# Level masks given their own buffers and built at kernel start; decay-row fetch issued one head ahead; decay work and row-sum steps reordered in the heads

A Trainium2 kernel in raw Bass, reviewed for correctness before it was run.

## The reference

~~~python
import jax, jax.numpy as jnp
from jax import lax
import numpy as np
D_MODEL = 2048
BATCH = 1
SEQ = 512
DEPTH = 1
HEAD_DIM = 128
GDN_HEADS = 8
GDN_WIDTH = GDN_HEADS * HEAD_DIM
GDN_CONV = 4
GDN_CHUNK = 64
MOBA_HEADS = 8
MOBA_WIDTH = MOBA_HEADS * HEAD_DIM
MOBA_BLOCK = 256
MOBA_TOPK = 3
MOBA_QCHUNK = 32
ROPE_THETA = 10000.0
EPS = 1e-6
N_BRANCH = 2
SPLIT_SIZES = [3 * GDN_WIDTH, GDN_WIDTH, GDN_HEADS, GDN_HEADS,
               3 * MOBA_WIDTH, MOBA_WIDTH, N_BRANCH * D_MODEL]
SPLIT_POINTS = [int(s) for s in np.cumsum(SPLIT_SIZES)[:-1]]
IN_COLS = int(sum(SPLIT_SIZES))
kernel_name = "hybrid_gdn_moba_gated_merge"
def rms_norm(x, w):
    xf = x.astype(jnp.float32)
    y = xf * lax.rsqrt(jnp.mean(xf * xf, axis=-1, keepdims=True) + EPS) * w.astype(jnp.float32)
    return y.astype(x.dtype)
def l2_norm(x):
    xf = x.astype(jnp.float32)
    return xf * lax.rsqrt(jnp.sum(xf * xf, axis=-1, keepdims=True) + EPS)
def causal_depthwise_conv(x, w):
    k_width, ch = w.shape
    return lax.conv_general_dilated(
        x, w[:, None, :].astype(x.dtype), window_strides=(1,), padding=[(k_width - 1, 0)],
        dimension_numbers=("NWC", "WIO", "NWC"), feature_group_count=ch)
def rope(x):
    t_len, d = x.shape[1], x.shape[3]
    inv_freq = ROPE_THETA ** (-jnp.arange(0, d, 2, dtype=jnp.float32) / d)
    ang = jnp.arange(t_len, dtype=jnp.float32)[:, None] * inv_freq[None, :]
    cos = jnp.cos(ang)[None, :, None, :]
    sin = jnp.sin(ang)[None, :, None, :]
    xf = x.astype(jnp.float32)
    x1, x2 = xf[..., : d // 2], xf[..., d // 2:]
    return jnp.concatenate([x1 * cos - x2 * sin, x2 * cos + x1 * sin], axis=-1).astype(x.dtype)
def gated_delta_rule(q, k, v, g, beta):
    b_sz, t_len, n_h, d_k = q.shape
    d_v = v.shape[-1]
    c = GDN_CHUNK
    n_c = t_len // c
    def to_chunks(t):
        return t.astype(jnp.float32).reshape(b_sz, n_c, c, n_h, -1).transpose(1, 0, 3, 2, 4)
    q = to_chunks(q) * (d_k ** -0.5)
    k = to_chunks(k)
    v = to_chunks(v)
    g = g.astype(jnp.float32).reshape(b_sz, n_c, c, n_h).transpose(1, 0, 3, 2)
    beta = beta.astype(jnp.float32).reshape(b_sz, n_c, c, n_h).transpose(1, 0, 3, 2)
    cum_g = jnp.cumsum(g, axis=-1)
    causal = jnp.tril(jnp.ones((c, c), dtype=bool))
    strict = jnp.tril(jnp.ones((c, c), dtype=bool), k=-1)
    decay_mat = jnp.exp(jnp.where(causal, cum_g[..., :, None] - cum_g[..., None, :], -jnp.inf))
    kk = jnp.einsum("nbhid,nbhjd->nbhij", k, k)
    a_mat = jnp.where(strict, beta[..., :, None] * kk * decay_mat, 0.0)
    eye = jnp.eye(c, dtype=jnp.float32)
    rhs = jnp.concatenate([v * beta[..., None], k * (beta * jnp.exp(cum_g))[..., None]], axis=-1)
    sol = lax.linalg.triangular_solve(eye + a_mat, rhs, left_side=True, lower=True,
                                      unit_diagonal=True)
    u, w = sol[..., :d_v], sol[..., d_v:]
    qk = jnp.einsum("nbhid,nbhjd->nbhij", q, k) * decay_mat
    q_dec = q * jnp.exp(cum_g)[..., None]
    k_dec = k * jnp.exp(cum_g[..., -1:] - cum_g)[..., None]
    g_last = jnp.exp(cum_g[..., -1])
    def step(state, xs):
        q_c, k_c, u_c, w_c, qk_c, gl_c = xs
        v_new = u_c - jnp.einsum("bhcd,bhde->bhce", w_c, state)
        o_c = jnp.einsum("bhcd,bhde->bhce", q_c, state) + jnp.einsum("bhij,bhje->bhie", qk_c, v_new)
        state = state * gl_c[..., None, None] + jnp.einsum("bhcd,bhce->bhde", k_c, v_new)
        return state, o_c
    s0 = jnp.zeros((b_sz, n_h, d_k, d_v), jnp.float32)
    _, o = lax.scan(step, s0, (q_dec, k_dec, u, w, qk, g_last))
    return o.transpose(1, 0, 3, 2, 4).reshape(b_sz, t_len, n_h, d_v)
def moba_attention(q, k, v):
    b_sz, t_len, n_h, d = q.shape
    bs = MOBA_BLOCK
    n_blk = -(-t_len // bs)
    pad = n_blk * bs - t_len
    n_sel = max(1, min(MOBA_TOPK, n_blk - 1))
    qc = MOBA_QCHUNK
    n_qc = t_len // qc
    scale = d ** -0.5
    q = q.transpose(0, 2, 1, 3)
    k = jnp.pad(k.transpose(0, 2, 1, 3), ((0, 0), (0, 0), (0, pad), (0, 0)))
    v = jnp.pad(v.transpose(0, 2, 1, 3), ((0, 0), (0, 0), (0, pad), (0, 0)))
    k_blocks = k.reshape(b_sz, n_h, n_blk, bs, d)
    v_blocks = v.reshape(b_sz, n_h, n_blk, bs, d)
    k_mean = jnp.mean(k_blocks.astype(jnp.float32), axis=3)
    q_blk = jnp.arange(t_len) // bs
    gate = jnp.einsum("bhtd,bhnd->bhtn", q.astype(jnp.float32), k_mean)
    gate = jnp.where(jnp.arange(n_blk)[None, :] < q_blk[:, None], gate, -jnp.inf)
    _, sel = lax.top_k(gate, n_sel)
    bi = jnp.arange(b_sz)[:, None, None, None]
    hi = jnp.arange(n_h)[None, :, None, None]
    def attend(args):
        q_c, sel_c, start = args
        pos = start + jnp.arange(qc)
        blk = start // bs
        k_own = lax.dynamic_slice_in_dim(k, blk * bs, bs, axis=2)
        v_own = lax.dynamic_slice_in_dim(v, blk * bs, bs, axis=2)
        s_own = jnp.einsum("bhqd,bhkd->bhqk", q_c, k_own).astype(jnp.float32) * scale
        s_own = jnp.where((blk * bs + jnp.arange(bs))[None, :] <= pos[:, None], s_own, -jnp.inf)
        k_sel = k_blocks[bi, hi, sel_c]
        v_sel = v_blocks[bi, hi, sel_c]
        s_sel = jnp.einsum("bhqd,bhqnkd->bhqnk", q_c, k_sel).astype(jnp.float32) * scale
        valid = jnp.arange(n_sel) < blk
        s_sel = jnp.where(valid[None, None, None, :, None], s_sel, -jnp.inf)
        s_sel = s_sel.reshape(b_sz, n_h, qc, n_sel * bs)
        p = jax.nn.softmax(jnp.concatenate([s_sel, s_own], axis=-1), axis=-1)
        p_sel = p[..., : n_sel * bs].reshape(b_sz, n_h, qc, n_sel, bs).astype(v.dtype)
        p_own = p[..., n_sel * bs:].astype(v.dtype)
        return (jnp.einsum("bhqnk,bhqnkd->bhqd", p_sel, v_sel)
                + jnp.einsum("bhqk,bhkd->bhqd", p_own, v_own))
    q_chunks = q.reshape(b_sz, n_h, n_qc, qc, d).transpose(2, 0, 1, 3, 4)
    sel_chunks = sel.reshape(b_sz, n_h, n_qc, qc, n_sel).transpose(2, 0, 1, 3, 4)
    starts = jnp.arange(n_qc, dtype=jnp.int32) * qc
    o = lax.map(attend, (q_chunks, sel_chunks, starts))
    return o.transpose(1, 0, 3, 2, 4).reshape(b_sz, t_len, n_h, d)
def setup_inputs(seed: int = 0) -> dict:
    key = jax.random.key(seed)
    ks = jax.random.split(key, 14)
    f32 = jnp.float32
    x = jax.random.normal(ks[0], (BATCH, SEQ, D_MODEL), f32)
    norm_w = 1.0 + 0.02 * jax.random.normal(ks[1], (DEPTH, D_MODEL), f32)
    w_in = jax.random.normal(ks[2], (DEPTH, D_MODEL, IN_COLS), f32) * D_MODEL ** -0.5
    gdn_conv_w = jax.random.normal(ks[3], (DEPTH, GDN_CONV, 3 * GDN_WIDTH), f32) * GDN_CONV ** -0.5
    gdn_a_log = jnp.log(jax.random.uniform(ks[4], (DEPTH, GDN_HEADS), f32, 1.0, 16.0))
    dt = jnp.exp(jax.random.uniform(ks[5], (DEPTH, GDN_HEADS), f32, np.log(1e-3), np.log(1e-1)))
    gdn_dt_bias = dt + jnp.log(-jnp.expm1(-dt))
    gdn_norm_w = 1.0 + 0.02 * jax.random.normal(ks[6], (DEPTH, HEAD_DIM), f32)
    moba_q_norm_w = 1.0 + 0.02 * jax.random.normal(ks[7], (DEPTH, HEAD_DIM), f32)
    moba_k_norm_w = 1.0 + 0.02 * jax.random.normal(ks[8], (DEPTH, HEAD_DIM), f32)
    w_out_gdn = jax.random.normal(ks[9], (DEPTH, GDN_WIDTH, D_MODEL), f32) * GDN_WIDTH ** -0.5
    w_out_moba = jax.random.normal(ks[10], (DEPTH, MOBA_WIDTH, D_MODEL), f32) * MOBA_WIDTH ** -0.5
    w_o = jax.random.normal(ks[11], (DEPTH, D_MODEL, D_MODEL), f32) * D_MODEL ** -0.5
    return {"x": x, "norm_w": norm_w, "w_in": w_in, "gdn_conv_w": gdn_conv_w,
            "gdn_a_log": gdn_a_log, "gdn_dt_bias": gdn_dt_bias, "gdn_norm_w": gdn_norm_w,
            "moba_q_norm_w": moba_q_norm_w, "moba_k_norm_w": moba_k_norm_w,
            "w_out_gdn": w_out_gdn, "w_out_moba": w_out_moba, "w_o": w_o}
def reference(x, norm_w, w_in, gdn_conv_w, gdn_a_log, gdn_dt_bias, gdn_norm_w,
              moba_q_norm_w, moba_k_norm_w, w_out_gdn, w_out_moba, w_o):
    b_sz, t_len, _ = x.shape
    for l in range(DEPTH):
        h = rms_norm(x, norm_w[l])
        proj = jnp.einsum("btd,dc->btc", h, w_in[l])
        gdn_qkv, gdn_z, gdn_b, gdn_a, moba_qkv, moba_z, gates = jnp.split(proj, SPLIT_POINTS, axis=-1)
        qkv = jax.nn.silu(causal_depthwise_conv(gdn_qkv, gdn_conv_w[l]))
        qa, ka, va = jnp.split(qkv, 3, axis=-1)
        qa = l2_norm(qa.reshape(b_sz, t_len, GDN_HEADS, HEAD_DIM))
        ka = l2_norm(ka.reshape(b_sz, t_len, GDN_HEADS, HEAD_DIM))
        va = va.reshape(b_sz, t_len, GDN_HEADS, HEAD_DIM)
        beta = jax.nn.sigmoid(gdn_b.astype(jnp.float32))
        g = -jnp.exp(gdn_a_log[l].astype(jnp.float32)) * jax.nn.softplus(
            gdn_a.astype(jnp.float32) + gdn_dt_bias[l].astype(jnp.float32))
        oa = gated_delta_rule(qa, ka, va, g, beta)
        oa = rms_norm(oa, gdn_norm_w[l]).astype(x.dtype)
        oa = oa.reshape(b_sz, t_len, GDN_WIDTH) * jax.nn.silu(gdn_z)
        y_gdn = jnp.einsum("btc,cd->btd", oa, w_out_gdn[l])
        qb, kb, vb = jnp.split(moba_qkv, 3, axis=-1)
        qb = rope(rms_norm(qb.reshape(b_sz, t_len, MOBA_HEADS, HEAD_DIM), moba_q_norm_w[l]))
        kb = rope(rms_norm(kb.reshape(b_sz, t_len, MOBA_HEADS, HEAD_DIM), moba_k_norm_w[l]))
        vb = vb.reshape(b_sz, t_len, MOBA_HEADS, HEAD_DIM)
        ob = moba_attention(qb, kb, vb).reshape(b_sz, t_len, MOBA_WIDTH) * jax.nn.silu(moba_z)
        y_moba = jnp.einsum("btc,cd->btd", ob, w_out_moba[l])
        g_gdn, g_moba = jnp.split(gates, N_BRANCH, axis=-1)
        merged = jax.nn.sigmoid(g_gdn) * y_gdn + jax.nn.sigmoid(g_moba) * y_moba
        x = x + jnp.einsum("btd,de->bte", merged, w_o[l])
    return x
_drawn_inputs = setup_inputs
def setup_inputs(seed=0):
    import zlib
    import numpy as np
    out = dict(_drawn_inputs(seed))
    spreads = {}
    factors = {'norm_w': 5.157, 'gdn_norm_w': 8.0, 'moba_q_norm_w': 8.0, 'moba_k_norm_w': 8.0}
    for name, (base, spread) in spreads.items():
        noise = np.random.default_rng([zlib.crc32(name.encode()), seed]).standard_normal(out[name].shape)
        drawn = base * np.exp(spread * noise) if base else spread * noise
        out[name] = __import__('jax').numpy.asarray(drawn.astype(out[name].dtype))
    for name, factor in factors.items():
        out[name] = (out[name] * factor).astype(out[name].dtype)
    return out
~~~

## The kernel before

This version passed the check below.

Parts that the change does not touch are left out, as marked.

~~~python
from contextlib import ExitStack
import numpy as np
import concourse.bass as bass
from concourse import mybir
F32 = mybir.dt.float32
F32R = mybir.dt.float32r
ALU = mybir.AluOpType
ACT = mybir.ActivationFunctionType
AX_X = mybir.AxisListType.X
P = 128
D = 2048
T = 512
NT = T // P
KT = D // P
H = 8
W = H * P
EPS = 1e-6
NEG = -1e30
LEAST = -43.0
COL_GDN = 0
COL_BETA = 4 * W
COL_MOBA = COL_BETA + 2 * H
COL_GATE = COL_MOBA + 4 * W
IN_COLS = COL_GATE + 2 * D
SCALE = float(P) ** -0.5
LNSCALE = float(np.log(SCALE))
STRIPES = (("gk", COL_GDN + W), ("gq", COL_GDN), ("gv", COL_GDN + 2 * W), ("gz", COL_GDN + 3 * W),
           ("bk", COL_MOBA + W), ("bq", COL_MOBA), ("bv", COL_MOBA + 2 * W), ("bz", COL_MOBA + 3 * W))
NW = len(STRIPES)
N1 = NW * H
BA_G = 11
X_SPLIT = 3 * D // 4
HALF = T // 2
COLS = 512
UK = 2
UNIT = UK * COLS
RINGS = 4
SLOT_A, SLOT_B, SLOT_C = range(3)
NP = 7
P11, P12, PS1, PS2, PS4, PS3, P22 = range(NP)
PAIR = (0, 1, 2, 0, 2, 0, 1)
FRESH = (True, True, True, False, False, False, True)
G_QUADS, Y_QUADS, W_QUADS = 4, 4, 2
Y0, YB, W0 = G_QUADS, G_QUADS + 2, G_QUADS + Y_QUADS
NQ = W0 + W_QUADS
BLOCK_ROW, BLOCK_COL = (0, 0, 1, 1), (0, 1, 1, 0)
BLOCK_ROLE = (0, 2, 1, 3)
COPY_ROLE = {0: 0, 2: 1, 3: 2, 5: 3}
BLOCK_PRODUCT = (P12, PS4, PS3, P22)
LEAD = RINGS
def ku(q):
    return 2 if Y0 <= q < W0 else 4
FIRST_ORDER = (P11, P12, PS1, PS2, PS4, PS3, P22)
ORDER = (P11, PS1, PS2, P12, PS4, PS3, P22)
# ... lines 55 to 88 left out
N_UNITS = sum(NP * ku(q) for q in range(NQ))
OWN, OF_A, OF_B, OF_MERGED = range(4)
STEP_AT = {(OF_A, PS1): 11, (OF_A, PS2): 12, (OF_A, PS4): 13, (OF_A, PS3): 14,
           (OF_B, PS1): 15, (OF_B, PS2): 16, (OF_B, PS4): 17, (OF_B, PS3): 18,
           (OF_MERGED, PS1): 20, (OF_MERGED, PS3): 21, (OF_MERGED, PS2): 22, (OF_MERGED, PS4): 23}
PART_FREE = (dict(zip((P11, P12, PS1, PS2, PS4, PS3, P22),
# ... lines 95 to 99 left out
HI_AT = {unit(3, PS4, 0): (OF_A, P11), unit(3, PS3, 0): (OF_A, PS1), unit(3, PS3, 1): (OF_A, PS2),
# ... lines 101 to 105 left out
BRANCH_AT = {unit(3, PS4, 1): ((OF_A, P11, "lo"),), unit(3, PS4, 3): ((OF_A, PS1, "sum"), (OF_A, PS2, "sum")),
# ... lines 107 to 117 left out
TURN, CAUGHT_UP = 4, 8
(C_ID, C_TRIU, C_DMASK, C_CMASK, C_STRICT, C_M16, C_L32, C_L64) = range(8)
NCONST = 8
LEVELS = (4, 8, 16, 32, 64)
NL = len(LEVELS)
PAIRED = P // 2
(HC_G, HC_CG, HC_B, HC_NB, HC_NBE, HC_KD, HC_GL) = range(7)
NHC = 7
RING = 4
R_CONV, R_GW, R_QW, R_KW = 0, 96, 97, 98
SEMS = """
# ... lines 129 to 145 left out
def hybrid_layer(nc, x, norm_w, w_in, gdn_conv_w, gdn_a_log, gdn_dt_bias, gdn_norm_w, moba_q_norm_w,
# ... lines 147 to 153 left out
    o_dram = nc.dram_tensor("branch_outputs", (2 * H, P, T), F32, kind="Internal").ap()
    cg_dram = nc.dram_tensor("decay_rows", (H, 2, T), F32, kind="Internal").ap()
    g_dram = nc.dram_tensor("gates", (G_QUADS, 4, P, 2 * COLS), F32, kind="Internal").ap()
    own_dram = nc.dram_tensor("row_sums", (4, P, 8, HALF), F32, kind="Internal").ap()
    m_dram = nc.dram_tensor("branch_a", (2, 4, P, 2 * COLS), F32, kind="Internal").ap()
    ctx = ExitStack()
    with ctx:
        def sb(name, shape, dt=F32, at=ctx):
            return at.enter_context(nc.sbuf_tensor(name, shape, dt))
        s = {n: ctx.enter_context(nc.semaphore(n)) for n in SEMS}
        bank = [ctx.enter_context(nc.psum_tensor(f"bank{i}", [P, 512], F32)) for i in range(8)]
        PJ = bank[0:2]
# ... lines 166 to 180 left out
        E = [sb(f"e_block{i}", [P, 2, COLS], at=late) for i in range(3)]
# ... lines 182 to 238 left out
        kr = sb("k_rope", [P, T], at=area)
        qr = sb("q_rope", [P, T], at=area)
        pt, pt_r = sb_both("pt", [P, 4, T], area)
        bv = sb("bv", [P, T], at=area)
        pr1 = sb("probs1", [P, T], at=area)
        vT = sb("vT", [P, T], at=area)
        stat = sb("softmax_stats", [P, 4, NT], at=area)
        cst = sb("cst", [P, NCONST - 1, P], at=area)
        rows2 = sb("decay_rows2", [P, 2, T], at=area)
        area.close()
        def plane(c):
            return cst[:, c - 1, :]
        triu = plane(C_TRIU)
        cos, sin = cossin[:, 0, :], cossin[:, 1, :]
        cg_row, nb_row = rows2[:, 0, :], rows2[:, 1, :]
        Eg, Yt = w2_, w2_
        dTb, L2 = w0_, w0_
        XTt = w1_
        Ud, vn = w3_, w3_
        Ld, o1 = w4_, w4_
        masked4 = plane(C_STRICT)
        steps = plane(C_L64)
        probs = [bv, pr1]
        dest = {"gk": rawc["gk"][:, 4:], "gq": rawc["gq"][:, 4:], "gv": rawc["gv"][:, 4:], "gz": zA[:],
                "bk": pt[:, 0, :], "bq": pt[:, 1, :], "bv": bv[:], "bz": zB[:]}
        def tile4(t):
            return slice(t * P, (t + 1) * P)
        def tile4h(t):
            return slice(t * P, t * P + P // 2), slice(t * P + P // 2, (t + 1) * P)
        def half_of(ap, b, which):
            return ap[:].rearrange("p (n s b) -> p n s b", s=2, b=b)[:, :, which, :]
        def half_tile(ap, t, b, which):
            return ap[:, tile4(t)].rearrange("p (n s b) -> p n s b", s=2, b=b)[:, :, which, :]
        def compact(ap, rows):
            return ap[:rows, :NT * PAIRED]
        def paired(k):
            at = plane((C_M16, C_L32)[k // 2])
            return at[:, (k % 2) * PAIRED:(k % 2 + 1) * PAIRED]
        def corner(ap, half):
            return q4(ap)[:P // 2, :, half * P // 2:(half + 1) * P // 2]
        def q4(ap):
            return ap[:].rearrange("p (t c) -> p t c", t=NT)
        def over(ap):
            return ap.unsqueeze(1).broadcast_to([P, NT, P])
        def hcb(kind):
            return hcol[:, kind, :].unsqueeze(2).broadcast_to([P, NT, P])
        def sums(i, which):
# ... lines 286 to 357 left out
        e_stored = (s["e_stored0"], s["e_stored1"], s["e_stored2"], s["e_stored3"])
        acc = (s["acc0"], s["acc1"], s["acc2"], s["acc3"])
        gate_loaded = (s["gate_loaded0"], s["gate_loaded1"])
        program = ctx.enter_context(nc.Block())
        @program.sync
        def _(sp):
            x_loaded = (s["x_loaded0"], s["x_loaded1"], s["x_loaded2"], s["x_loaded3"])
            def load_x(t):
                sp.dma_start(xt[:, t, :], xs[t * P:(t + 1) * P, :]).then_inc(x_loaded[t], 16)
            load_x(0)
            sp.dma_start(nw[:], norm_w.broadcast_to([P, D])).then_inc(s["nw_loaded"], 16)
            sp.dma_start(ident[:], consts[:, C_ID, :]).then_inc(s["ident_loaded"], 16)
            load_x(1)
            load_x(2)
            sp.dma_start(w16[:], w_in3[:, :, COL_BETA:COL_BETA + 2 * H]).then_inc(s["w16_loaded"], 16)
            load_x(3)
            loaded = (s["raw_loaded0"], s["raw_loaded1"], s["raw_loaded2"], s["raw_loaded3"])
            def slot_free(n):
                sp.wait_ge(s["win_done"], n - RING + 1)
            def load(n, slot, src):
                sp.dma_start(raw[slot][:].rearrange("p (k c) -> p k c", k=src.shape[1]), src)\
# ... lines 379 to 388 left out
            for row, src in ((R_CONV, gdn_conv_w[0].rearrange("j (c p) -> (j c) p", p=P)),
                             (R_GW, gdn_norm_w), (R_QW, moba_q_norm_w), (R_KW, moba_k_norm_w)):
                sp.dma_start(rows[row:row + src.shape[0], :], src).then_inc(s["rows_loaded"], 16)
            sp.dma_start(alog, gdn_a_log.broadcast_to([P, H])).then_inc(s["rows_loaded"], 16)
            sp.dma_start(dtb, gdn_dt_bias.broadcast_to([P, H])).then_inc(s["rows_loaded"], 16)
            load(1, 1, w_in3[:, :, STRIPES[1][1]:STRIPES[1][1] + P])
            sp.dma_start(cst[:], consts[:, C_ID + 1:, :]).then_inc(s["consts"], 16)
            for w in range(2, RING):
                load(w, w, w_in3[:, :, STRIPES[w][1]:STRIPES[w][1] + P])
# ... lines 398 to 487 left out
            def load_own(i, dst, sem):
                sp.wait_ge(s["own_stored"], 16 * 4)
                sp.dma_start(dst, own_dram[i]).then_inc(sem, 16)
            load_11(0)
# ... lines 492 to 504 left out
        def _(pool):
# ... lines 506 to 509 left out
            for t in range(NT):
                part = xt[:, t, X_SPLIT:]
                pool.wait_ge(s["x_rstd"], 3 * t + 3)
                pool.tensor_scalar(part, part, rsx[:, t:t + 1], None, ALU.mult).then_inc(s["x_scaled_b"], 1)
                pool.wait_ge(s["x_scaled_b"], 2 * t + 1)
                pool.tensor_tensor(part, part, nw[:, X_SPLIT:], ALU.mult).then_inc(s["x_scaled_b"], 1)
            pool.wait_ge(s["ba_mm"], 1)
            for k in ("gk", "gq", "gv"):
                pool.memset(rawc[k][:, 0:4], 0.0).then_inc(s["sets"], 1)
            def decay_row(h):
                pool.wait_ge(s["cg_eg"], h)
                pool.wait_ge(s["cg_arg"], 3 * h)
                pool.wait_ge(s["cg_dts"], 4 * h)
                pool.dma_start(rows2[:], cg_dram[bass.ds(h, 1), :, :].broadcast_to([P, 2, T])).then_inc(s["cg_rows"], 16)
            def decay_parts(h):
                pool.wait_ge(s["cg_dl"], h + 1)
                pool.tensor_tensor(q4(dL), q4(dL), hcb(HC_NB), ALU.mult).then_inc(s["cg_dts"], 1)
                pool.wait_ge(s["masks"], 2 * NL - 1)
                pool.wait_ge(s["Ud"], h)
                pool.wait_ge(s["n2_mm"], h)
                pool.tensor_tensor(q4(dTb), q4(dT), over(masked4), ALU.mult).then_inc(s["cg_dts"], 1)
                pool.wait_ge(s["Ld"], h)
                pool.wait_ge(s["cg_dts"], 4 * h + 1)
                pool.tensor_tensor(q4(dLm), q4(dL), over(masked4), ALU.mult).then_inc(s["cg_dts"], 1)
                if not (isinstance(h, int) and h == 0):
                    pool.wait_ge(s["cg_rows"], 16 * (NT + h))
                pool.wait_ge(s["cg_dts"], 4 * h + 2)
                pool.tensor_tensor(dTb[:], dTb[:], nb_row, ALU.mult).then_inc(s["cg_dts"], 1)
            def head(h, p):
                if p is not None:
                    decay_row(h)
                decay_parts(h)
                if h is last:
                    store_own(0)
                if p is not None:
                    pool.wait_ge(s["ob"], h)
                    pool.dma_start(o_dram[bass.ds(p + H, 1)].rearrange("o p t -> p (o t)"), pr1[:])\
                        .then_inc(s["ob_out"], 16)
                if h is last:
                    store_own(1)
                    store_own(2)
                    store_own(3)
                pool.wait_ge(s["rope_loaded"], 16)
                for c, r in ((0, kr), (1, qr)):
                    pool.wait_ge(s["b_n"], 2 * h + c + 1)
                    pool.wait_ge(s["s_mm"], 4 * h)
                    pool.tensor_tensor(r[:], pt[:, c, :], cos, ALU.mult).then_inc(s["b_cos"], 1)
                pool.wait_ge(s["o_2"], h + 1)
                pool.dma_start(o_dram[bass.ds(h, 1)].rearrange("o p t -> p (o t)"), o1[:]).then_inc(s["o_out"], 16)
            last = H - 1
            def store_own(i):
                pool.wait_ge(s["a_step"], (3, 5, 7, 10)[i])
                pool.dma_start(own_dram[i], own).then_inc(s["own_stored"], 16)
            pool.wait_ge(s["hc_set"], 2 + NHC + 2)
            for t in range(NT):
                pool.dma_start(cg_dram[:, :, tile4(t)], cg_rows[t * H:(t + 1) * H, :, :]).then_inc(s["cg_rows"], 16)
            head(0, None)
            pool.wait_ge(s["cg_rows"], 16 * NT)
            with pool.Fori(1, H - 1) as i:
                head(i, i - 1)
            head(last, last - 1)
            pool.wait_ge(s["ob"], H)
            pool.dma_start(o_dram[2 * H - 1], pr1[:]).then_inc(s["ob_out"], 16)
            def add_22(q, j):
                pool.wait_ge(s["op_lo"], unit(q, PS1, j) + 1)
                pool.dma_start(ops[:, SLOT_A, j, :].rearrange("p (k c) -> p k c", k=UK), right(q, 1, 1, j),
                               accum_op=ALU.add).then_inc(acc[j], 16)
            def finish_block(q, i):
                e = flat(block(q, i))
# ... lines 579 to 584 left out
                elif q < W0:
# ... lines 586 to 589 left out
                    if b > 0:
                        pool.wait_ge(s["part_added"], 16 * b)
                    pool.dma_start(e, m_dram[q - YB, k], accum_op=ALU.add).then_inc(s["part_added"], 16)
                else:
                    pool.wait_ge(s["c_add"], 2 * (4 * q + i) + 2)
                    pool.wait_ge(s["stage_a"], 48)
                    pool.dma_start(token_block(outs, q, i), block(q, i)[:], accum_op=ALU.add).then_inc(e_stored[i], 16)
            for q in range(NQ):
                if q == W0:
# ... lines 599 to 613 left out
        def _(pe):
            def products(slot, k0, k1):
# ... lines 616 to 623 left out
                if k1 == KT:
                    mm.then_inc(s["win_done"], 1)
            def products_half(slot, half):
                tok = slice(half * T // 2, (half + 1) * T // 2)
                for k in range(KT):
# ... lines 629 to 644 left out
            def turn(ps, src):
                for t in range(NT):
                    mm = pe.transpose(ps[:, tile4(t)], src[:, tile4(t)], ident[:])
                return mm
            def cgrow(h):
                pe.wait_ge(s["hcol"], h + 1)
                for t in range(NT):
# ... lines 652 to 667 left out
            def kk(h):
                pe.wait_ge(s["cg_eg"], h + 1)
                four(G2, cv["gk"], cv["gk"]).then_inc(s["kk_mm"], 1)
            def qk(h):
# ... lines 672 to 687 left out
            def ma(h, k):
# ... lines 689 to 692 left out
                elif k < NL - 1:
                    pe.wait_ge(s["X"], NL * h + k)
                if k == NL - 1:
                    for t in range(NT):
# ... lines 697 to 709 left out
            def mb(h, k):
                if k < NL - 1:
                    pe.wait_ge(s["Y"], NL * h + k + 1)
                    pe.wait_ge(s["XT"], NL * h + k + 1)
                if k == NL - 1:
# ... lines 715 to 1021 left out
        def _(act):
# ... lines 1023 to 1037 left out
            def evac(h, w):
# ... lines 1039 to 1051 left out
                act.activation(dest[name], PJ[w % 2][:], ACT.Copy).then_inc(s["win_evac"], 1)
            def cgrow(h):
                first = isinstance(h, int) and h == 0
                if first:
                    act.wait_ge(s["cgrow_mm"], 1)
                    act.activation(nb_row, G1[:], ACT.Copy)
                    act.wait_ge(s["cg_arg"], 1)
                else:
                    act.wait_ge(s["cg_rows"], 16 * (NT + h))
                    act.wait_ge(s["mb_mm"], NL * h)
                act.activation(Eg[:], G2[:] if first else cg_row, ACT.Exp).then_inc(s["cg_eg"], 1)
                act.wait_ge(s["cg_arg"], 3 * h + 2)
                act.activation(dT[:], dT[:], ACT.Exp).then_inc(s["cg_dt"], 1)
                act.wait_ge(s["cg_arg"], 3 * h + 3)
                act.activation(dL[:], dL[:], ACT.Exp, scale=-1.0).then_inc(s["cg_dl"], 1)
            def silu(h, c):
                act.wait_ge(s["clampd"], 3 * h + c + 1)
# ... lines 1069 to 1091 left out
            def ma(h, k):
                act.wait_ge(s["ma_mm"], NL * h + k + 1)
                if k == NL - 1:
                    act.activation(corner(Yt, 1), corner(G0, 1), ACT.Copy).then_inc(s["Y"], 1)
                else:
                    m = P - LEVELS[k]
                    act.activation(q4(XTt)[:m, :, :m], q4(G1)[:m, :, :m], ACT.Copy).then_inc(s["XT"], 1)
            def vnew(h, t):
                act.wait_ge(s["vn_mm"], 4 * h + t + 1)
                act.activation(vn[:, tile4(t)], G1[:, :P], ACT.Copy).then_inc(s["vn"], 1)
            def gnorm_sq(h):
                act.wait_ge(s["o_mm"], 4 * h + 4)
# ... lines 1104 to 1140 left out
            def pTc(h, t):
                act.wait_ge(s["pT_mm"], 4 * h + t + 1)
                act.activation(pt[:, 0:t + 1, tile4(t)],
                               A2[:, :(t + 1) * P].rearrange("p (k c) -> p k c", c=P), ACT.Copy).then_inc(s["pT"], 1)
            def split_next(i, w):
                c = w + 1
                split(i * NW + c, c % RING, i * (NW // RING) + (c // RING + 1))
            def head(h, p):
                if p is not None:
                    evac(p, NW - 1)
                    split_next(h, 0)
                    cgrow(h)
                if p is not None:
                    softmax(p, 0)
                    zsig(p, 1)
                    softmax(p, 1)
                    pTc(p, 0)
                    softmax(p, 2)
                    pTc(p, 1)
                    softmax(p, 3)
                    evac(h, 0)
# ... lines 1162 to 1266 left out
            def op_hi(n):
                q, p, j = place(n)
                if n < LEAD:
                    act.wait_ge(s["ma_mm"], NL * H)
                else:
                    act.wait_ge(s["pe_unit"], n - LEAD + 1)
# ... lines 1273 to 1419 left out
        def _(dve):
# ... lines 1421 to 1458 left out
            def sq_lo(h, c):
                k = ("gk", "gq")[c]
                dve.wait_ge(s["sq_hi"], 2 * h + c + 1)
                dve.tensor_tensor(rawc_r[k][:, 4:], rawc[k][:, 4:], onorm_r[:].bitcast(F32), ALU.subtract).then_inc(s["sq_lo"], 1)
            def norm(h, c):
                name = ("gk", "gq")[c]
                dve.wait_ge(s["rn"], 2 * h + c + 1)
                dve.tensor_tensor(cv[name][:], cv[name][:], rawc[name][:, 4:], ALU.mult).then_inc(s["norm"], 1)
            def kT(h):
                dve.wait_ge(s["kT_mm"], h + 1)
                dve.wait_ge(s["st_mm"], 3 * h)
                dve.tensor_tensor(q4(kdec), q4(G0), hcb(HC_KD), ALU.mult).then_inc(s["kdec"], 1)
            def kk(h):
                dve.wait_ge(s["kk_mm"], h + 1)
                dve.wait_ge(s["cg_dts"], 4 * h + 4)
                dve.wait_ge(s["o_mm"], 4 * h)
                dve.tensor_tensor(Ud[:], G2[:], dTb[:], ALU.mult).then_inc(s["Ud"], 1)
                dve.wait_ge(s["o_out"], 16 * h)
                dve.tensor_tensor(Ld[:], G2[:], dLm[:], ALU.mult).then_inc(s["Ld"], 1)
            def kk_rest(h):
                dve.wait_ge(s["Ud"], h + 1)
                dve.wait_ge(s["vn_mm"], 4 * h)
                dve.tensor_tensor(q4(xa), q4(Ud), over(ident[:]), ALU.add).then_inc(s["X1"], 1)
                dve.wait_ge(s["ma_mm"], NL * h)
                dve.tensor_tensor(Ln[:], G2[:], dL[:], ALU.mult).then_inc(s["Ln"], 1)
            def qk(h):
                dve.wait_ge(s["cg_dt"], h + 1)
                dve.wait_ge(s["qk_mm"], h + 1)
                dve.tensor_tensor(qkT[:], G1[:], dT[:], ALU.mult).then_inc(s["qkd"], 1)
                dve.wait_ge(s["cg_eg"], h + 1)
                dve.wait_ge(s["norm"], 2 * h + 2)
                dve.tensor_tensor(qdec[:], cv["gq"][:], Eg[:], ALU.mult).then_inc(s["qdec"], 1)
            def n2(h):
                dve.wait_ge(s["n2_mm"], h + 1)
                dve.wait_ge(s["X1"], h + 1)
                dve.tensor_tensor(xa[:], G2[:], xa[:], ALU.add).then_inc(s["X2"], 1)
            def vTs(h):
                dve.wait_ge(s["vT_mm"], h + 1)
                dve.tensor_tensor(q4(vb), q4(G1), hcb(HC_B), ALU.mult).then_inc(s["vb"], 1)
            def ma(h, k):
                dve.wait_ge(s["ma_mm"], NL * h + k + 1)
                if k == NL - 1:
                    dve.tensor_copy(corner(XTt, 0), corner(G1, 0)).then_inc(s["XT"], 1)
                else:
# ... lines 1503 to 1507 left out
                    pairs = paired(k)[:m].unsqueeze(1).broadcast_to([m, NT, PAIRED])
                    dve.tensor_tensor(y, g, pairs, ALU.mult).then_inc(s["Y"], 1)
            def mb(h, k):
                dve.wait_ge(s["mb_mm"], NL * h + k + 1)
                if k == 0:
                    dve.wait_ge(s["X2"], h + 1)
                else:
                    dve.wait_ge(s["X"], NL * h + k)
                if k == NL - 1:
                    x, g = corner(xa, 1), corner(G2, 1)
                else:
                    b, m = LEVELS[k], P - LEVELS[k]
                    x = half_of(xa, b, 1)[:m]
                    g = compact(G2, m).rearrange("p (n b) -> p n b", b=b)
                dve.tensor_tensor(x, g, x, ALU.add).then_inc(s["X"], 1)
            def kS(h, t):
                dve.wait_ge(s["ks_mm"], 3 * h + t)
                dve.wait_ge(s["vb"], h + 1)
                dve.scalar_tensor_tensor(vb[:, tile4(t)], G1[:, :P], hcol[:, HC_NBE, t:t + 1], vb[:, tile4(t)],
                                         ALU.mult, ALU.add).then_inc(s["vbk"], 1)
            def state(h, t):
                dve.wait_ge(s["st_mm"], 3 * h + t + 1)
                if t == 0:
                    dve.tensor_copy(st[0][:], G2[:, :P]).then_inc(s["st"], 1)
                else:
                    dve.wait_ge(s["st"], 3 * h + t)
                    dve.scalar_tensor_tensor(st[t % 2][:], st[(t - 1) % 2][:], hcol[:, HC_GL, t:t + 1], G2[:, :P],
                                             ALU.mult, ALU.add).then_inc(s["st"], 1)
            def o_lo_(h):
                dve.wait_ge(s["o_hi"], h + 1)
                dve.tensor_tensor(onorm_r[:], onorm[:], w1_r[:].bitcast(F32), ALU.subtract).then_inc(s["o_lo"], 1)
            def gnorm(h):
                dve.wait_ge(s["o_rn"], h + 1)
# ... lines 1541 to 1545 left out
            def zclamp(h, b):
                dve.wait_ge(s["win_evac"], h * NW + (4, 8)[b])
                dve.tensor_scalar(zt[:], (zA, zB)[b][:], LEAST, None, ALU.max).then_inc(s["zclamp"], 1)
            def zmul(h, b):
                z = (zA, zB)[b]
# ... lines 1551 to 1556 left out
            def b_norm(h, c):
# ... lines 1558 to 1571 left out
                dve.wait_ge(s["b_cos"], 2 * h + c + 1)
                dve.tensor_tensor(r[:], r[:], pt[:, 3, :], ALU.add).then_inc(s["b_rope"], 1)
            def bvTs(h):
                dve.wait_ge(s["bvT_mm"], h + 1)
                dve.wait_ge(s["pv_mm"], h)
                dve.tensor_copy(vT[:], A2[:]).then_inc(s["bvT"], 1)
            def softmax_max(h, t):
# ... lines 1579 to 1582 left out
                dve.wait_ge(s["s_mask"], 4 * h + t + 1)
                dve.tensor_reduce(stat[:, 0, t:t + 1], ps[:, :(t + 1) * P], AX_X, ALU.max).then_inc(s["s_max"], 1)
                dve.wait_ge(s["s_max"], 4 * h + t + 1)
                dve.tensor_scalar(stat[:, 1, t:t + 1], stat[:, 0, t:t + 1], -SCALE, None, ALU.mult)\
# ... lines 1587 to 1595 left out
                dve.wait_ge(s["zs"], 2 * h + 2)
                dve.tensor_tensor(pr1[:], A0[:], zB[:], ALU.mult).then_inc(s["ob"], 1)
            def head(h, p):
                n = h * NW
                if p is None:
                    decays()
                    dve.wait_ge(s["sets"], 7)
                    conv(h, 0)
                    cumulated()
                    level_masks()
                    split(n + 2, 2)
                    silu(h, 0)
                    head_columns()
                    columns(h)
                    sq_lo(h, 0)
                    cgrow(h)
                    dve.wait_ge(s["ba_mm"], 4)
                    dve.tensor_copy(cg_rows[:, 0, :], A2[:NT * H, P:2 * P]).then_inc(s["hc_set"], 1)
                    dve.tensor_scalar(cg_rows[:, 1, :], A2[:NT * H, 2 * P:3 * P], -1.0, None, ALU.mult)\
                        .then_inc(s["hc_set"], 1)
                else:
                    columns(h)
                    if h is last:
                        own_step(1)
                        own_step(2)
                    split(n + 1, 1)
                    cgrow(h)
                    softmax_max(p, 0)
                    zclamp(p, 1)
                    softmax_max(p, 1)
                    softmax_norm(p, 0)
                    zmul(p, 1)
                    softmax_max(p, 2)
                    softmax_norm(p, 1)
                    if h is last:
                        own_step(3)
# ... lines 1632 to 1659 left out
                ma(h, 1)
                conv(h, 2)
                mb(h, 1)
                if h is last:
                    own_step(7)
                ma(h, 2)
                silu(h, 2)
                mb(h, 2)
                if h is last:
                    own_step(8)
                split(n + 5, 1)
                ma(h, 3)
                zclamp(h, 0)
                if h is last:
                    own_step(9)
                mb(h, 3)
                if h is last:
                    own_step(10)
                vTs(h)
                zmul(h, 0)
                ma(h, 4)
                mb(h, 4)
                split(n + 6, 2)
                b_lo(h, 0)
                state(h, 0)
                kS(h, 1)
                b_norm(h, 0)
                state(h, 1)
                kS(h, 2)
                state(h, 2)
                split(n + 7, 3)
                b_lo(h, 1)
                kS(h, 3)
                o_lo_(h)
                b_norm(h, 1)
                gnorm(h)
                if h is last:
                    op_lo(0)
                else:
                    split(n + 8, 0)
                bvTs(h)
            last = H - 1
            dve.wait_ge(s["nw_loaded"], 16)
            def x_scale(t):
                dve.wait_ge(s["x_rstd"], 3 * t + 3)
                dve.scalar_tensor_tensor(xt[:, t, :X_SPLIT], xt[:, t, :X_SPLIT], rsx[:, t:t + 1],
                                         nw[:, :X_SPLIT], ALU.mult, ALU.mult).then_inc(s["x_scaled_a"], 1)
            def x_lo(t):
                for q in range(4):
                    dve.wait_ge(s["x_hi"], 4 * t + q + 1)
                    dve.tensor_tensor(h_lo[:, 4 * q:4 * q + 4, tile4(t)], q4((G0, G1, G2, A0)[q]),
                                      h_hi[:, 4 * q:4 * q + 4, tile4(t)].bitcast(F32), ALU.subtract)\
# ... lines 1712 to 1717 left out
            dve.wait_ge(s["w16_hi"], 1)
            dve.tensor_tensor(w16s[:, :, 1, :], w16[:], w16s[:, :, 0, :].bitcast(F32), ALU.subtract).then_inc(s["w16_lo"], 1)
            x_scale(3)
            x_lo(2)
# ... lines 1722 to 1727 left out
            def decays():
                dve.wait_ge(s["ba_mm"], 2)
                dve.wait_ge(s["rows_loaded"], 96)
                parts = A0[:, :NT * 4 * H].rearrange("p (t b c) -> p t b c", t=NT, b=2)
                dve.tensor_copy(ab, parts[:, :, 0, :]).then_inc(s["hc_set"], 1)
                dve.wait_ge(s["hc_set"], 1)
                dve.tensor_tensor(ab, ab, parts[:, :, 1, :], ALU.add).then_inc(s["hc_set"], 1)
                dve.wait_ge(s["hc_set"], 2)
                dve.tensor_scalar(ba[:, 0], ab[:, :, 0:H], LEAST, None, ALU.max).then_inc(s["ba_step"], 1)
                dve.tensor_tensor(ba[:, 1], ab[:, :, H:2 * H], dtb.unsqueeze(1).broadcast_to([P, NT, H]), ALU.add)\
                    .then_inc(s["ba_step"], 1)
# ... lines 1739 to 1743 left out
                                         ALU.mult, ALU.mult).then_inc(s["ba_step"], 1)
            def cumulated():
                dve.wait_ge(s["ba_mm"], 3)
                cg = A2[:, :NT * H].rearrange("p (t h) -> p t h", t=NT)
                gl = A2[:, NT * H:2 * NT * H].rearrange("p (t h) -> p t h", t=NT)
                dve.tensor_copy(ba[:, 1], cg).then_inc(s["ba_step"], 1)
                dve.tensor_copy(ba[:, 2], gl).then_inc(s["ba_step"], 1)
                dve.wait_ge(s["ba_step"], 13)
                dve.tensor_tensor(ba[:, 3], ba[:, 2], ba[:, 1], ALU.subtract).then_inc(s["ba_step"], 1)
            def level_masks():
                dve.wait_ge(s["consts"], 16)
                at, sums_of = 0, {}
                for k, b in enumerate(LEVELS[:NL - 1]):
                    sums_of[b] = steps[:, at:at + P // b]
                    at += P // b
                    dve.tensor_reduce(sums_of[b], ident[:].rearrange("p (n b) -> p n b", b=b), AX_X, ALU.max)\
                        .then_inc(s["masks"], 1)
                dve.wait_ge(s["masks"], NL - 1)
                b = LEVELS[0]
                dve.tensor_tensor(masked4.rearrange("p (n b) -> p n b", b=b),
                                  sums_of[b].unsqueeze(2).broadcast_to([P, P // b, b]),
                                  ident[:].rearrange("p (n b) -> p n b", b=b), ALU.subtract).then_inc(s["masks"], 1)
                for k, b in enumerate(LEVELS[:NL - 1]):
                    dve.tensor_copy(paired(k).rearrange("p (n b) -> p n b", b=b),
                                    sums_of[b].rearrange("p (n s) -> p n s", s=2)[:, :, 0].unsqueeze(2)
                                    .broadcast_to([P, PAIRED // b, b])).then_inc(s["masks"], 1)
                dve.wait_ge(s["masks"], 2 * NL - 1)
            def head_columns():
                dve.wait_ge(s["ba_step"], 17)
                dve.tensor_tensor(ba[:, 4], ba[:, 4], ba[:, 0], ALU.mult).then_inc(s["ba_step"], 1)
                dve.wait_ge(s["ba_step"], 18)
                for kind, b in ((HC_G, 5), (HC_CG, 1), (HC_B, 0), (HC_KD, 3), (HC_GL, 2)):
                    dve.tensor_copy(hc[:, :, kind, :], ba[:, b].rearrange("p t h -> p h t")).then_inc(s["hc_set"], 1)
                for kind, b in ((HC_NB, 0), (HC_NBE, 4)):
                    dve.tensor_scalar(hc[:, :, kind, :], ba[:, b].rearrange("p t h -> p h t"), -1.0, None, ALU.mult)\
                        .then_inc(s["hc_set"], 1)
                dve.wait_ge(s["hc_set"], 2 + NHC)
            a11h, a11l = region(h_hi, 0, 0).bitcast(F32), region(h_lo, 0, 0).bitcast(F32)
            a12h, a12l = region(h_hi, 1, 0).bitcast(F32), region(h_lo, 1, 0).bitcast(F32)
            a21h, a21l = region(h_hi, 0, 1).bitcast(F32), region(h_lo, 0, 1).bitcast(F32)
            a22h, a22l = region(h_hi, 1, 1).bitcast(F32), region(h_lo, 1, 1).bitcast(F32)
            def a_step(n, dst, a, b, op):
                dve.wait_ge(s["a_step"], n - 1)
                dve.tensor_tensor(dst, a, b, op).then_inc(s["a_step"], 1)
            def own_step(n):
                if n == 1:
                    dve.tensor_tensor(own, a21h, a22h, ALU.add).then_inc(s["a_step"], 1)
                elif n == 2:
                    a_step(2, own, own, a21l, ALU.add)
                elif n == 3:
                    a_step(3, own, own, a22l, ALU.add)
                elif n == 4:
                    dve.wait_ge(s["own_stored"], 16)
                    a_step(4, own, own, a11h, ALU.subtract)
                elif n == 5:
                    a_step(5, own, own, a11l, ALU.subtract)
                elif n == 6:
                    dve.wait_ge(s["own_stored"], 32)
                    a_step(6, own, own, a12h, ALU.subtract)
                elif n == 7:
                    a_step(7, own, own, a12l, ALU.subtract)
                elif n == 8:
                    dve.wait_ge(s["own_stored"], 48)
                    a_step(8, own, a21h, a11h, ALU.subtract)
                elif n == 9:
                    a_step(9, own, own, a21l, ALU.add)
                else:
                    a_step(10, own, own, a11l, ALU.subtract)
            head(0, None)
            with dve.Fori(1, H - 1) as i:
                head(i, i - 1)
            def op_lo(n):
                q, p, j = place(n)
                dve.wait_ge(s["op_hi"], n + 1)
                if n < 2:
                    dve.wait_ge(s["mb_mm"], NL * H)
                elif n < RINGS:
                    dve.wait_ge(s["o_mm"], 4 * H)
                dve.tensor_tensor(ring_lo[:, n % RINGS, :], operand(q, p, j),
                                  ring_hi[:, n % RINGS, :].bitcast(F32), ALU.subtract).then_inc(s["op_lo"], 1)
            head(last, last - 1)
            def block_add(q, i):
# ... lines 1826 to 1828 left out
                for t in range(2):
                    ps = bank[2 * PAIR[p] + t]
                    if i == 1:
                        dve.tensor_tensor(e[:, t, :], e[:, t, :], ps[:], ALU.subtract).then_inc(s["c_add"], 1)
                    else:
                        dve.tensor_tensor(e[:, t, :], ps[:], e[:, t, :], ALU.subtract if i == 2 else ALU.add)\
# ... lines 1835 to 1837 left out
                if q < Y0:
                    dve.tensor_scalar(flat(e), flat(e), LEAST, None, ALU.max).then_inc(s["g_clamp"], 1)
                elif q < W0:
                    b = 4 * (q - Y0) + i
                    dve.wait_ge(gate_loaded[b % 2], 16 * (b // 2 + 1))
                    dve.tensor_tensor(flat(e), flat(e), gate_tile(b), ALU.mult).then_inc(s["y_g"], 1)
            def lo_part(n, dst, src, hi):
                dve.wait_ge(s["a_hi"], n)
                dve.tensor_tensor(dst, src, hi.bitcast(F32), ALU.subtract).then_inc(s["a_lo"], 1)
            def own_lo(p):
                hi, lo, src = {PS1: (sums(0, 0), sums(0, 1), sums32(0)), PS2: (sums(1, 0), sums(1, 1), sums32(1)),
# ... lines 1849 to 1988 left out
_INS = ["x", "norm_w", "w_in", "gdn_conv_w", "gdn_a_log", "gdn_dt_bias", "gdn_norm_w", "moba_q_norm_w",
# ... lines 1990 to 2008 left out
def kernel(**inputs):
# ... lines 2010 to 2016 left out
    for name, a in arrays.items():
        args.append(nc.dram_tensor(name, a.shape, mybir.dt.from_np(a.dtype), kind="ExternalInput").ap())
    args.append(nc.dram_tensor("out_0_dram", (1, T, D), F32, kind="ExternalOutput").ap())
# ... lines 2020 to 2023 left out
~~~

## The change

The change takes work off the critical path at the start of the kernel and of each head. The level masks no longer overwrite planes of `cst`, so they can be built as soon as the identity has arrived, and the identity is now the first load. The decay rows of head h+1 are fetched while head h runs, so the scalar and vector engines can do `cgrow(h)` first in their head. The last steps of the Strassen row sums are cut into halves and spread through the last head, so that no single one blocks the vector engine for long.

~~~diff
--- before.py
+++ after.py
@@ -244,8 +244,11 @@
         vT = sb("vT", [P, T], at=area)
         stat = sb("softmax_stats", [P, 4, NT], at=area)
         cst = sb("cst", [P, NCONST - 1, P], at=area)
         rows2 = sb("decay_rows2", [P, 2, T], at=area)
+        masked4 = sb("masked4", [P, P], at=area)
+        pairs4 = sb("pairs", [P, 4, PAIRED], at=area)
+        steps = sb("level_rows", [P, PAIRED], at=area)
         area.close()
         def plane(c):
             return cst[:, c - 1, :]
         triu = plane(C_TRIU)
@@ -255,10 +258,8 @@
         dTb, L2 = w0_, w0_
         XTt = w1_
         Ud, vn = w3_, w3_
         Ld, o1 = w4_, w4_
-        masked4 = plane(C_STRICT)
-        steps = plane(C_L64)
         probs = [bv, pr1]
         dest = {"gk": rawc["gk"][:, 4:], "gq": rawc["gq"][:, 4:], "gv": rawc["gv"][:, 4:], "gz": zA[:],
                 "bk": pt[:, 0, :], "bq": pt[:, 1, :], "bv": bv[:], "bz": zB[:]}
         def tile4(t):
@@ -271,10 +272,9 @@
             return ap[:, tile4(t)].rearrange("p (n s b) -> p n s b", s=2, b=b)[:, :, which, :]
         def compact(ap, rows):
             return ap[:rows, :NT * PAIRED]
         def paired(k):
-            at = plane((C_M16, C_L32)[k // 2])
-            return at[:, (k % 2) * PAIRED:(k % 2 + 1) * PAIRED]
+            return pairs4[:, k, :]
         def corner(ap, half):
             return q4(ap)[:P // 2, :, half * P // 2:(half + 1) * P // 2]
         def q4(ap):
             return ap[:].rearrange("p (t c) -> p t c", t=NT)
@@ -363,11 +363,11 @@
         def _(sp):
             x_loaded = (s["x_loaded0"], s["x_loaded1"], s["x_loaded2"], s["x_loaded3"])
             def load_x(t):
                 sp.dma_start(xt[:, t, :], xs[t * P:(t + 1) * P, :]).then_inc(x_loaded[t], 16)
+            sp.dma_start(ident[:], consts[:, C_ID, :]).then_inc(s["ident_loaded"], 16)
             load_x(0)
             sp.dma_start(nw[:], norm_w.broadcast_to([P, D])).then_inc(s["nw_loaded"], 16)
-            sp.dma_start(ident[:], consts[:, C_ID, :]).then_inc(s["ident_loaded"], 16)
             load_x(1)
             load_x(2)
             sp.dma_start(w16[:], w_in3[:, :, COL_BETA:COL_BETA + 2 * H]).then_inc(s["w16_loaded"], 16)
             load_x(3)
@@ -515,31 +515,36 @@
                 pool.tensor_tensor(part, part, nw[:, X_SPLIT:], ALU.mult).then_inc(s["x_scaled_b"], 1)
             pool.wait_ge(s["ba_mm"], 1)
             for k in ("gk", "gq", "gv"):
                 pool.memset(rawc[k][:, 0:4], 0.0).then_inc(s["sets"], 1)
+            def store_rows():
+                pool.wait_ge(s["hc_set"], 2 + NHC + 2)
+                for t in range(NT):
+                    pool.dma_start(cg_dram[:, :, tile4(t)], cg_rows[t * H:(t + 1) * H, :, :]).then_inc(s["cg_rows"], 16)
+                pool.wait_ge(s["cg_rows"], 16 * NT)
             def decay_row(h):
-                pool.wait_ge(s["cg_eg"], h)
-                pool.wait_ge(s["cg_arg"], 3 * h)
                 pool.wait_ge(s["cg_dts"], 4 * h)
                 pool.dma_start(rows2[:], cg_dram[bass.ds(h, 1), :, :].broadcast_to([P, 2, T])).then_inc(s["cg_rows"], 16)
             def decay_parts(h):
                 pool.wait_ge(s["cg_dl"], h + 1)
                 pool.tensor_tensor(q4(dL), q4(dL), hcb(HC_NB), ALU.mult).then_inc(s["cg_dts"], 1)
                 pool.wait_ge(s["masks"], 2 * NL - 1)
                 pool.wait_ge(s["Ud"], h)
                 pool.wait_ge(s["n2_mm"], h)
-                pool.tensor_tensor(q4(dTb), q4(dT), over(masked4), ALU.mult).then_inc(s["cg_dts"], 1)
+                pool.tensor_tensor(q4(dTb), q4(dT), over(masked4[:]), ALU.mult).then_inc(s["cg_dts"], 1)
                 pool.wait_ge(s["Ld"], h)
                 pool.wait_ge(s["cg_dts"], 4 * h + 1)
-                pool.tensor_tensor(q4(dLm), q4(dL), over(masked4), ALU.mult).then_inc(s["cg_dts"], 1)
+                pool.tensor_tensor(q4(dLm), q4(dL), over(masked4[:]), ALU.mult).then_inc(s["cg_dts"], 1)
                 if not (isinstance(h, int) and h == 0):
                     pool.wait_ge(s["cg_rows"], 16 * (NT + h))
                 pool.wait_ge(s["cg_dts"], 4 * h + 2)
                 pool.tensor_tensor(dTb[:], dTb[:], nb_row, ALU.mult).then_inc(s["cg_dts"], 1)
             def head(h, p):
-                if p is not None:
-                    decay_row(h)
                 decay_parts(h)
+                if p is None:
+                    store_rows()
+                if h is not last:
+                    decay_row(h + 1)
                 if h is last:
                     store_own(0)
                 if p is not None:
                     pool.wait_ge(s["ob"], h)
@@ -559,13 +564,9 @@
             last = H - 1
             def store_own(i):
                 pool.wait_ge(s["a_step"], (3, 5, 7, 10)[i])
                 pool.dma_start(own_dram[i], own).then_inc(s["own_stored"], 16)
-            pool.wait_ge(s["hc_set"], 2 + NHC + 2)
-            for t in range(NT):
-                pool.dma_start(cg_dram[:, :, tile4(t)], cg_rows[t * H:(t + 1) * H, :, :]).then_inc(s["cg_rows"], 16)
             head(0, None)
-            pool.wait_ge(s["cg_rows"], 16 * NT)
             with pool.Fori(1, H - 1) as i:
                 head(i, i - 1)
             head(last, last - 1)
             pool.wait_ge(s["ob"], H)
@@ -1146,11 +1147,11 @@
                 c = w + 1
                 split(i * NW + c, c % RING, i * (NW // RING) + (c // RING + 1))
             def head(h, p):
                 if p is not None:
+                    cgrow(h)
                     evac(p, NW - 1)
                     split_next(h, 0)
-                    cgrow(h)
                 if p is not None:
                     softmax(p, 0)
                     zsig(p, 1)
                     softmax(p, 1)
@@ -1601,9 +1602,8 @@
                     decays()
                     dve.wait_ge(s["sets"], 7)
                     conv(h, 0)
                     cumulated()
-                    level_masks()
                     split(n + 2, 2)
                     silu(h, 0)
                     head_columns()
                     columns(h)
@@ -1617,10 +1617,10 @@
                     columns(h)
                     if h is last:
                         own_step(1)
                         own_step(2)
+                    cgrow(h)
                     split(n + 1, 1)
-                    cgrow(h)
                     softmax_max(p, 0)
                     zclamp(p, 1)
                     softmax_max(p, 1)
                     softmax_norm(p, 0)
@@ -1665,22 +1665,28 @@
                 ma(h, 2)
                 silu(h, 2)
                 mb(h, 2)
                 if h is last:
-                    own_step(8)
+                    own_step(8, 0)
                 split(n + 5, 1)
                 ma(h, 3)
                 zclamp(h, 0)
                 if h is last:
-                    own_step(9)
+                    own_step(8, 1)
                 mb(h, 3)
                 if h is last:
-                    own_step(10)
+                    own_step(9, 0)
                 vTs(h)
+                if h is last:
+                    own_step(9, 1)
                 zmul(h, 0)
                 ma(h, 4)
                 mb(h, 4)
+                if h is last:
+                    own_step(10, 0)
                 split(n + 6, 2)
+                if h is last:
+                    own_step(10, 1)
                 b_lo(h, 0)
                 state(h, 0)
                 kS(h, 1)
                 b_norm(h, 0)
@@ -1697,9 +1703,28 @@
                     op_lo(0)
                 else:
                     split(n + 8, 0)
                 bvTs(h)
+            def level_masks():
+                dve.wait_ge(s["ident_loaded"], 16)
+                at, sums_of = 0, {}
+                for k, b in enumerate(LEVELS[:NL - 1]):
+                    sums_of[b] = steps[:, at:at + P // b]
+                    at += P // b
+                    dve.tensor_reduce(sums_of[b], ident[:].rearrange("p (n b) -> p n b", b=b), AX_X, ALU.max)\
+                        .then_inc(s["masks"], 1)
+                dve.wait_ge(s["masks"], NL - 1)
+                b = LEVELS[0]
+                dve.tensor_tensor(masked4[:].rearrange("p (n b) -> p n b", b=b),
+                                  sums_of[b].unsqueeze(2).broadcast_to([P, P // b, b]),
+                                  ident[:].rearrange("p (n b) -> p n b", b=b), ALU.subtract).then_inc(s["masks"], 1)
+                for k, b in enumerate(LEVELS[:NL - 1]):
+                    dve.tensor_copy(paired(k).rearrange("p (n b) -> p n b", b=b),
+                                    sums_of[b].rearrange("p (n s) -> p n s", s=2)[:, :, 0].unsqueeze(2)
+                                    .broadcast_to([P, PAIRED // b, b])).then_inc(s["masks"], 1)
             last = H - 1
+            level_masks()
+            dve.wait_ge(s["masks"], 2 * NL - 1)
             dve.wait_ge(s["nw_loaded"], 16)
             def x_scale(t):
                 dve.wait_ge(s["x_rstd"], 3 * t + 3)
                 dve.scalar_tensor_tensor(xt[:, t, :X_SPLIT], xt[:, t, :X_SPLIT], rsx[:, t:t + 1],
@@ -1749,26 +1774,8 @@
                 dve.tensor_copy(ba[:, 1], cg).then_inc(s["ba_step"], 1)
                 dve.tensor_copy(ba[:, 2], gl).then_inc(s["ba_step"], 1)
                 dve.wait_ge(s["ba_step"], 13)
                 dve.tensor_tensor(ba[:, 3], ba[:, 2], ba[:, 1], ALU.subtract).then_inc(s["ba_step"], 1)
-            def level_masks():
-                dve.wait_ge(s["consts"], 16)
-                at, sums_of = 0, {}
-                for k, b in enumerate(LEVELS[:NL - 1]):
-                    sums_of[b] = steps[:, at:at + P // b]
-                    at += P // b
-                    dve.tensor_reduce(sums_of[b], ident[:].rearrange("p (n b) -> p n b", b=b), AX_X, ALU.max)\
-                        .then_inc(s["masks"], 1)
-                dve.wait_ge(s["masks"], NL - 1)
-                b = LEVELS[0]
-                dve.tensor_tensor(masked4.rearrange("p (n b) -> p n b", b=b),
-                                  sums_of[b].unsqueeze(2).broadcast_to([P, P // b, b]),
-                                  ident[:].rearrange("p (n b) -> p n b", b=b), ALU.subtract).then_inc(s["masks"], 1)
-                for k, b in enumerate(LEVELS[:NL - 1]):
-                    dve.tensor_copy(paired(k).rearrange("p (n b) -> p n b", b=b),
-                                    sums_of[b].rearrange("p (n s) -> p n s", s=2)[:, :, 0].unsqueeze(2)
-                                    .broadcast_to([P, PAIRED // b, b])).then_inc(s["masks"], 1)
-                dve.wait_ge(s["masks"], 2 * NL - 1)
             def head_columns():
                 dve.wait_ge(s["ba_step"], 17)
                 dve.tensor_tensor(ba[:, 4], ba[:, 4], ba[:, 0], ALU.mult).then_inc(s["ba_step"], 1)
                 dve.wait_ge(s["ba_step"], 18)
@@ -1784,32 +1791,24 @@
             a22h, a22l = region(h_hi, 1, 1).bitcast(F32), region(h_lo, 1, 1).bitcast(F32)
             def a_step(n, dst, a, b, op):
                 dve.wait_ge(s["a_step"], n - 1)
                 dve.tensor_tensor(dst, a, b, op).then_inc(s["a_step"], 1)
-            def own_step(n):
-                if n == 1:
-                    dve.tensor_tensor(own, a21h, a22h, ALU.add).then_inc(s["a_step"], 1)
-                elif n == 2:
-                    a_step(2, own, own, a21l, ALU.add)
-                elif n == 3:
-                    a_step(3, own, own, a22l, ALU.add)
-                elif n == 4:
-                    dve.wait_ge(s["own_stored"], 16)
-                    a_step(4, own, own, a11h, ALU.subtract)
-                elif n == 5:
-                    a_step(5, own, own, a11l, ALU.subtract)
-                elif n == 6:
-                    dve.wait_ge(s["own_stored"], 32)
-                    a_step(6, own, own, a12h, ALU.subtract)
-                elif n == 7:
-                    a_step(7, own, own, a12l, ALU.subtract)
-                elif n == 8:
-                    dve.wait_ge(s["own_stored"], 48)
-                    a_step(8, own, a21h, a11h, ALU.subtract)
-                elif n == 9:
-                    a_step(9, own, own, a21l, ALU.add)
-                else:
-                    a_step(10, own, own, a11l, ALU.subtract)
+            def own_op(n, half):
+                k = slice(4 * half, 4 * half + 4)
+                a, b, op = {1: (a21h, a22h, ALU.add), 2: (own, a21l, ALU.add), 3: (own, a22l, ALU.add),
+                            4: (own, a11h, ALU.subtract), 5: (own, a11l, ALU.subtract), 6: (own, a12h, ALU.subtract),
+                            7: (own, a12l, ALU.subtract), 8: (a21h, a11h, ALU.subtract), 9: (own, a21l, ALU.add),
+                            10: (own, a11l, ALU.subtract)}[n]
+                return dve.tensor_tensor(own[:, k], a[:, k], b[:, k], op)
+            def own_step(n, half=None):
+                if half != 1:
+                    if n in (4, 6, 8):
+                        dve.wait_ge(s["own_stored"], 8 * (n - 2))
+                    if n > 1:
+                        dve.wait_ge(s["a_step"], n - 1)
+                    own_op(n, 0)
+                if half != 0:
+                    own_op(n, 1).then_inc(s["a_step"], 1)
             head(0, None)
             with dve.Fori(1, H - 1) as i:
                 head(i, i - 1)
             def op_lo(n):
~~~

## The check

The check is the build for the chip, then a run in the instruction-level simulator with its race detector on. The run must end, and the outputs must be finite and agree with the reference within bounds. The ways it can end:

A. it passes
B. a data race: two accesses to the same memory (SBUF, PSUM or DRAM) that nothing orders, a PSUM bank conflict among them
C. a semaphore race: a wait that different increments can meet, or an increment or clear that is not ordered with a wait and can change what the wait sees
D. deadlock or hang: instructions wait on each other for ever, whether the build finds the cycle, the simulator stops, or the run times out
E. NaN or inf turns up in an output or on the way
F. wrong values: finite, but they differ from the reference by more than the check allows
G. a read of memory that was never written or still holds another tile's data, or an access out of bounds
H. the build refuses the kernel: no space, an operand or instruction that the hardware rules do not allow, or a check of the builder such as low-precision accumulation
I. the chip stops the program with an error

## The review, before the run

**`rows2`, now refilled one head early.** The riskiest edit drops `pool.wait_ge(s["cg_eg"], h)` and `pool.wait_ge(s["cg_arg"], 3 * h)` and keeps only `pool.wait_ge(s["cg_dts"], 4 * h)`, called with h+1.
- The readers in head h are the `Eg` exponential (scalar), the `cg_arg` steps (vector) and the `nb_row` product (Pool).
- The fourth `cg_dts` of head h is that Pool product. Pool had already passed `wait_ge(s["cg_dl"], h + 1)`.
- `cg_dl` is raised by the scalar engine after its `Eg` instruction and after `cg_arg >= 3h+3`. All three readers are therefore behind `4*(h+1)`.
- In head 0 the scalar engine's write of `nb_row` has no increment of its own. It is covered by the same later increment, as it already was for Pool's read.

**`cg_rows` counts.** Four stores give 64, and `store_rows` waits for 64 before any load. The load for head h makes `16*(NT+h)`. The next load is issued only after all waiters of the current one have passed, so no wait can be met by the wrong transfer. Loads cover heads 1 (from head 0), 2 to 7 (trips 1 to 6), and none from the last head.

**`store_rows` after `decay_parts(0)`.** `hc_set >= 11` is reached on the vector engine after `cgrow(0)` and `ba_mm` 4, and before `kk`, so nothing there needs Pool. `decay_parts(0)` still sees `hcol`, because `columns(0)` precedes `cgrow(0)` and `cg_dl` follows it. `cg_rows` cannot share bytes with `dL`, `dTb` or `dLm`, because the earlier version wrote those with the stores still in flight.

**Order of `cgrow(h)`.** The scalar engine now waits on `cg_arg` before `evac(p, 7)` and `split_next(h, 0)`. The vector engine must reach `cgrow(h)` without either of them. Its split `n+1`, which needs the scalar half, was moved behind `cgrow(h)`, so the two sides agree. Before that it runs `split(n+8, 0)` and `bvTs(p)` of the previous head. These appear to need only stripe 6 and the earlier split, though part of the tensor-engine order is not shown. `Eg` shares `w2_` with `Yt`, and `mb_mm >= NL*h` still guards it.

**Lost `consts` wait on the vector engine.** `cumulated()` waits `ba_mm` 3. That result should come from the tensor engine's `triu` product, which needs the same load and ran before the old mask code. The ordering should survive transitively.

**Masks.** The row sums need 32+16+8+4 = 60 columns, and `steps` has 64. `pairs4` holds four planes for k = 0 to 3. Increments are 4+1+4 = 9 = `2*NL-1`, matching both waits. Visible uses of `masked4` became `masked4[:]`.

**Row sums.** `8*(n-2)` gives 16, 32 and 48 for steps 4, 6 and 8. Operands and signs match the old table. Each step increments only on its second half, and the next step's first half waits for that, which also covers the next second half. `own_step(10, 1)` runs before `b_norm(h, 0)`, which needs Pool past `store_own(3)`, so no cycle forms.

**Least trusted place: where the three new buffers lie.** They add 512 + 1024 + 256 bytes per partition at the end of `area`, which shares memory with buffers of other phases.
- They are written at once, while `xt` and `nw` are loading. `rawc` waits `ba_mm` before its memset, so the start of the area appears shared.
- `cst`, near the end, is loaded early with no wait visible beside it. Together with the visible sizes (about 45 KiB early against well over 60 KiB of area), this puts the new tail clear of `xt`.
- A late buffer just past the old end, such as `own`, cannot be excluded from the text. Nor can a full memory, although four dead planes left in `cst` suggest slack.

Numerics are unchanged: the same operations run on the same values.

Chances: A 0.70, B 0.11, C 0.02, D 0.06, E 0.01, F 0.03, G 0.02, H 0.04, I 0.01.

Forecast: A

## The result

The version passed the check. It also gave the right result on a Trainium2 chip.

## Why

**The early refill of `rows2`.** Pool now issues `decay_row(h + 1)` in every head h but the last, straight after `decay_parts(h)`, except that in head 0 `store_rows()` comes between them. The waits on `cg_eg` and `cg_arg` are gone, and only `pool.wait_ge(s["cg_dts"], 4 * h)` is left, called with h + 1.

The fourth `cg_dts` of a head is Pool's `dTb[:], dTb[:], nb_row` product. Before it, Pool passed `pool.wait_ge(s["cg_dl"], h + 1)`. The scalar engine raises `cg_dl` after its `Eg` exponential, which reads `cg_row` in every head but the first, and after `act.wait_ge(s["cg_arg"], 3 * h + 3)`. The body of the vector engine's `cgrow` is left out; if its reads of the rows are the steps that raise `cg_arg`, the scalar, vector and Pool readers all finish before the refill.

Had the wait stayed at the old value 4h, the refill could have begun while that Pool product was still reading `nb_row`, a race (not run). Had the call stayed before `decay_parts(h)` with 4(h + 1), Pool would have waited for an increment that it issues later itself (not run).

**The counts of `cg_rows`.** The four stores give 64, and `store_rows` waits for `16 * NT`, which is 64, before any load. The load for head h brings the total to `16 * (NT + h)`: 80 for head 1, 176 for head 7. Each load is issued only after Pool's own wait on the one before, so no two loads are in flight on this semaphore.

**`store_rows` after `decay_parts(0)`.** It waits for `hc_set` 11, which is 2 + 7 + 2. The vector engine raises the last two right after `cgrow(0)` and `ba_mm` 4, with no visible wait on Pool between.

**The masks.** The row sums take 32 + 16 + 8 + 4 = 60 of the 64 columns of `steps`. The increments are 4 + 1 + 4 = 9, which is `2 * NL - 1`. The sums are read back on the engine that wrote them, behind `dve.wait_ge(s["masks"], NL - 1)`. The Trainium skill ("VectorE: DVE Perf Modes") states that such a read can be stale without a semaphore.

**The halved row sums.** The first half of a step raises nothing. The second half is later on the same engine and raises `a_step` once, so the total is still 10 and `(3, 5, 7, 10)` still names finished steps. `8 * (n - 2)` gives 16, 32 and 48, as before.

The position of the last half matters. On the vector engine `own_step(10, 1)` stands before `b_norm(h, 0)`. On Pool `store_own(3)`, which needs `a_step` 10, stands before the products that raise `b_cos`. With the half moved below the `b_cos` wait of that `b_norm`, the vector engine would wait for Pool's `b_cos`, and Pool at `store_own(3)` for the vector engine's later half: a deadlock (not run).

**What is not settled.** The addresses of `masked4`, `pairs4` and `steps` are not printed. They can be written while x is still loading, and the passing run shows no conflict, but the text gives no layout that proves it. The vector engine also lost its wait on `consts`. The pass is consistent with cover through `ba_mm` 3 and the tensor engine, but the lines that would show it are left out.

## On a chip

This version did give the right result on a Trainium2 chip, so nothing is open for that run. In general a simulator pass alone does not settle what a chip does. By the Trainium skill ("DMA: Bandwidth & Descriptors") two DMAs in flight on one semaphore can meet a wait early, and in this code the `cg_rows` waits escape that by waiting for the full total of the four stores and then keeping one load in flight.

## The review in hindsight

The forecast, A, was right. The step that decided it was tracing the dropped waits through `cg_dl`: "All three readers are therefore behind `4*(h+1)`." That replaces two removed waits by a chain of printed lines, except for the vector engine's `cgrow`, whose body is left out. The counts of `cg_rows`, `masks` and `a_step` hold as well; the new order of `cgrow(h)` rests in part on lines that are left out.

The review also saw why `own_step(10, 1)` must stand before `b_norm(h, 0)`.

One step was weaker than it sounds. The figure "well over 60 KiB of area" is not a count of printed lines: the visible tail from `kr` to `rows2` comes to about 25.6 KiB, and the rest was inferred. The review did name this as the least trusted place, and gave a race 0.11. The `consts` point was likewise marked as "should survive transitively", which is as far as the printed text goes.

## What to carry to other kernels

When a refill is moved earlier and waits are dropped, list every reader and writer of the buffer on every engine and show that the one wait left comes after all of them through printed increments. When a step is split and only the last part increments, recount the waits, and check that the part stands before any wait that the other engine can meet only after it has passed its own wait for the part. When buffers get their own memory and are written earlier, ask which loads are in flight over those addresses at that time. A read on the engine that wrote the data still needs a semaphore wait that covers the write, or an explicit drain.
